# A change to a kernel

A Trainium2 kernel in raw Bass. Each change is traced through the code before it is run; then its result is given, and at the end why.

## The inputs

From the reference program:

~~~python
D_MODEL = 1024
BATCH = 1
SEQ = 1024
DEPTH = 1
DEC_BATCH = 1
DEC_SEQ = 64
PAST_LEN = 1024
CHUNK = 64
N_META = 16
HEAD_DIM = 64
A_HEADS = D_MODEL // HEAD_DIM
A_KV_HEADS = A_HEADS // 8
WINDOW = 128
WIN_CHUNKS = WINDOW // CHUNK
B_HEADS = D_MODEL // HEAD_DIM
B_KV_HEADS = 1
IDX_HEADS = 8
IDX_DIM = 64
TOPK_MAX = 256
Q_BLOCK = 128
INDEX_SCALE = (IDX_HEADS * IDX_DIM) ** -0.5
D_FF = 4 * D_MODEL
META_SLOTS = 2 * A_KV_HEADS + 2 * B_KV_HEADS
SPLIT_SIZES = (A_HEADS * HEAD_DIM, A_KV_HEADS * HEAD_DIM, A_KV_HEADS * HEAD_DIM,
               B_HEADS * HEAD_DIM, B_KV_HEADS * HEAD_DIM, B_KV_HEADS * HEAD_DIM,
               IDX_HEADS * IDX_DIM, IDX_DIM, IDX_HEADS, D_MODEL, D_MODEL)
D_IN = (A_HEADS + 2 * A_KV_HEADS + B_HEADS + 2 * B_KV_HEADS) * HEAD_DIM + IDX_HEADS * IDX_DIM + IDX_DIM + IDX_HEADS + 2 * D_MODEL
EPS = 1e-6
kernel_name = "hybrid_swa_sink_dsa_stream_step"
_drawn_inputs = setup_inputs
def setup_inputs(seed: int = 0) -> dict:
    key = jax.random.key(seed)
    ks = jax.random.split(key, 20)
    f32 = jnp.float32
    win = min(WINDOW, PAST_LEN)
    nrm = lambda k, shape, sc=1.0: jax.random.normal(k, shape, f32) * sc
    gain = lambda k: 1.0 + 0.05 * jax.random.normal(k, (DEPTH, D_MODEL), f32)
    return {
        "x_prompt": nrm(ks[0], (BATCH, SEQ, D_MODEL)),
        "x_sample": nrm(ks[1], (DEC_BATCH, DEC_SEQ, D_MODEL)),
        "cache_k_a": nrm(ks[2], (DEPTH, DEC_BATCH, win, A_KV_HEADS, HEAD_DIM)),
        "cache_v_a": nrm(ks[3], (DEPTH, DEC_BATCH, win, A_KV_HEADS, HEAD_DIM)),
        "cache_k_b": nrm(ks[4], (DEPTH, DEC_BATCH, PAST_LEN, B_KV_HEADS, HEAD_DIM)),
        "cache_v_b": nrm(ks[5], (DEPTH, DEC_BATCH, PAST_LEN, B_KV_HEADS, HEAD_DIM)),
        "cache_ki_b": nrm(ks[6], (DEPTH, DEC_BATCH, PAST_LEN, IDX_DIM)),
        "cache_meta": nrm(ks[7], (DEPTH, DEC_BATCH, N_META, META_SLOTS, HEAD_DIM)),
        "meta_tokens": nrm(ks[8], (N_META, D_MODEL)),
        "g_pre_mix": gain(ks[9]),
        "w_in": nrm(ks[10], (DEPTH, D_MODEL, D_IN), D_MODEL ** -0.5),
        "attn_sinks": nrm(ks[11], (DEPTH, A_HEADS), 0.5),
        "w_o": nrm(ks[12], (DEPTH, D_MODEL, D_MODEL), D_MODEL ** -0.5),
        "g_post_mix": gain(ks[13]),
        "g_pre_mlp": gain(ks[14]),
        "w_up": nrm(ks[15], (DEPTH, D_MODEL, D_FF), D_MODEL ** -0.5),
        "w_down": nrm(ks[16], (DEPTH, D_FF, D_MODEL), D_FF ** -0.5),
        "g_post_mlp": gain(ks[17]),
    }
def setup_inputs(seed=0):
    import zlib
    import numpy as np
    out = dict(_drawn_inputs(seed))
    spreads = {}
    factors = {'attn_sinks': 6.13}
    for name, (base, spread) in spreads.items():
        noise = np.random.default_rng([zlib.crc32(name.encode()), seed]).standard_normal(out[name].shape)
        drawn = base * np.exp(spread * noise) if base else spread * noise
        out[name] = __import__('jax').numpy.asarray(drawn.astype(out[name].dtype))
    for name, factor in factors.items():
        out[name] = (out[name] * factor).astype(out[name].dtype)
    return out
~~~

## The kernel

This version passes the check below. Parts that the changes do not touch are left out, as marked.

~~~python
from contextlib import ExitStack
from dataclasses import dataclass
from itertools import count
from math import prod
import concourse.bass as bass
from concourse import mybir
F32 = mybir.dt.float32
F32R = mybir.dt.float32r
ALU = mybir.AluOpType
ACT = mybir.ActivationFunctionType
P = 128
D = 1024
KT = D // P
# ... lines 14 to 16 left out
CHUNK = 64
N_PROMPT, N_SAMPLE, N_META = 1024, 64, 16
N_QUERY = N_PROMPT + N_SAMPLE
N_TOK = N_QUERY + N_META
TILES = 9
SAMPLE_TILE = 8
# ... lines 23 to 28 left out
RAW, STAGE, BANKS, SCORES = 4, 3, 4, 4
INDEX_SCALE = (IDX_HEADS * HD) ** -0.5
QA, KA, QB, QI, KI, GA, D_IN = 0, 1024, 1280, 2432, 2944, 3016, 5064
KB = 2304
T_COLS = [(KA, 256), (KB, 128), (KI, 72)]
T_WIDTH = sum(n for _, n in T_COLS)
# ... lines 35 to 40 left out
def tile_rows(t):
    return P if t < SAMPLE_TILE else N_SAMPLE
# ... lines 43 to 46 left out
    c["ident"] = sb("ident", [P, P])
# ... lines 48 to 59 left out
    sem = lambda n: top.enter_context(nc.semaphore(n))
# ... lines 61 to 65 left out
X_IN = 4
# ... lines 67 to 74 left out
    col = 0
# ... lines 76 to 79 left out
    first = sum(16 * len(T_COLS) for m in range(n % RAW, min(n + 1, KT), RAW))
# ... lines 81 to 85 left out
        sb = lambda n, s, d=F32: ctx.enter_context(nc.sbuf_tensor(n, s, d))
        sem = lambda n: top.enter_context(nc.semaphore(n))
# ... lines 88 to 90 left out
        squares = sb("squares", [P, D])
        sum_sq = sb("sum_sq", [P, TILES])
# ... lines 93 to 95 left out
        rstd = sb("rstd", [P, TILES])
        newton = sb("newton", [P, TILES])
        gain = sb("gain", [P, D])
# ... lines 99 to 107 left out
        def toks(t):
            return slice(t * P, t * P + tile_tokens(t))
# ... lines 110 to 270 left out
CHUNKS = [(TOKEN_MAJOR, T_COLS)]
# ... lines 272 to 276 left out
TOK_BLOCKS = [(0, 364), (364, 362), (726, 362)]
# ... lines 278 to 302 left out
COL = HD + 1
# ... lines 304 to 315 left out
def place(nc, *specs):
    out, used = {}, 0
    with ExitStack() as ctx:
        for spec in specs:
            if isinstance(spec, int):
                if spec > used:
                    ctx.enter_context(nc.sbuf_tensor(f"left_out{next(PLACED)}", [P, (spec - used) // 4], F32))
# ... lines 323 to 335 left out
    first = [("kp", [P, 2, N_PROMPT], F32R), ("ks", [P, 2, N_QUERY], F32R), ("rel", [P, 2, N_QUERY], F32),
             ("stage", [P, STAGE, 512], F32), ("w_idx", [P, TILES, IDX_HEADS], F32)]
# ... lines 338 to 360 left out
def projection(nc, top, c, b2, ws, kv, raw, ps, w_in, caches, cache_ki_b, attn_sinks, t_scr, q_scr, gate_scr, dist_scr):
    N_CH = len(CHUNKS)
    cache_k_a, cache_v_a, cache_k_b, cache_v_b, cache_meta = caches
    GROUPS = key_groups(kv, raw)
    sem = lambda n: top.enter_context(nc.semaphore(n))
# ... lines 366 to 374 left out
    idx_done, rel_done, weighted, added = sem("p2_idx_done"), sem("p2_rel_done"), sem("p2_weighted"), sem("p2_added")
# ... lines 376 to 381 left out
    kt_turned, kt_hi_done, kt_raw_done, kt_lo_done = (sem(f"p3_k_{n}") for n in ("turned", "hi_done", "raw_done", "lo_done"))
# ... lines 383 to 389 left out
    REVERSED_AT = 512
# ... lines 391 to 394 left out
        first = max(0, 4 * (g - 1))
# ... lines 396 to 399 left out
        at = REVERSED_AT if by_removal(i) else N_META
# ... lines 401 to 408 left out
    K_GROUPS = [(0, 4, P, kp, 0), (4, 4, P, kp, 512), (8, 4, P, ks, 0), (12, 4, P, ks, 512), (16, 1, N_SAMPLE, ks, PAST)]
    with nc.Block() as block:
        @block.sync
        def _(sp):
            def store(ch, g):
                kind, segs = CHUNKS[ch]
                f, t0, n = groups_of(ch)[g]
# ... lines 416 to 418 left out
                if kind == GATE:
                    col = (segs[0][0] - GA) // 2
# ... lines 421 to 458 left out
            def load_first_queries():
                for e in range(2):
                    at = block_in_pair(0, e) * CHUNK
# ... lines 462 to 495 left out
        def _(act):
# ... lines 497 to 505 left out
            def evacuate(ch, g):
                kind, segs = CHUNKS[ch]
                f, t0, n = groups_of(ch)[g]
# ... lines 509 to 512 left out
                dst = stage[:, u % STAGE, :]
# ... lines 514 to 523 left out
            def keys_hi(j):
                _, tiles, n, dst, col = K_GROUPS[j]
# ... lines 526 to 677 left out
        def _(dve):
# ... lines 679 to 683 left out
            for half in range(2):
                rows = slice(half * HD, (half + 1) * HD)
                first = N_PROMPT - 2 * CHUNK + half * HD
                for kind in range(3):
                    at = 0
                    for part in BAND_ORDER[kind]:
# ... lines 690 to 692 left out
                        else:
                            col = first + part * CHUNK
# ... lines 695 to 709 left out
            def ready(i):
# ... lines 711 to 713 left out
                if i == 0:
                    dve.wait_ge(wi_copied, TILES)
                    for h in range(IDX_HEADS):
# ... lines 717 to 719 left out
                        else:
                            dve.wait_ge(added, h)
                            dve.scalar_tensor_tensor(out=work, in0=rel[:r, h % 2, 0:n], scalar=w_idx[:r, t, h:h + 1], in1=work,
                                                     op0=ALU.mult, op1=ALU.add).then_inc(added, 1)
                dve.wait_ge(added, IDX_HEADS * (i + 1))
# ... lines 725 to 768 left out
        def _(pe):
            def group(ch, g):
                kind = CHUNKS[ch][0]
                f, t0, n = groups_of(ch)[g]
# ... lines 773 to 775 left out
                for k in range(KT):
# ... lines 777 to 784 left out
                    for j, (a, b) in enumerate(terms):
                        last = pe.matmul(out, a, b, start=(k == 0 and j == 0), stop=(k == KT - 1 and j == 2))
                last.then_inc(group_done, 1)
            def turn_keys(j):
# ... lines 789 to 793 left out
                for a in range(tiles):
                    last = pe.transpose(ps[:, 4 + j % 2, a * n:(a + 1) * n],
                                        k_raw[:n, first + a, :, :].rearrange("p u d -> p (u d)"), c["ident"][:n, :n])
                last.then_inc(k_turned, 1)
            def turn_attention_keys(j):
# ... lines 799 to 805 left out
                for a in range(group.n):
                    last = pe.transpose(ps[:, 4 + j % 4, a * group.rows:(a + 1) * group.rows],
                                        group.src[:, a].rearrange("p t d -> p (t d)"), c["ident"][0:group.rows, 0:group.rows])
                last.then_inc(kt_turned, 1)
            def index_scores(i, h):
# ... lines 811 to 820 left out
                for n0 in range(0, n, 512):
                    n1 = min(n, n0 + 512)
                    for part in range(2):
                        last = pe.matmul(ps_idx[:r, n0:n1], q_st[:, h, 0:r], keys[:, part, n0:n1],
                                         start=(part == 0), stop=(part == 1))
                last.then_inc(idx_done, 1)
# ... lines 827 to 850 left out
    first = b - 2
# ... lines 852 to 857 left out
class KeyGroup:
# ... lines 859 to 866 left out
    def copies(self, ps, j):
        out = []
        for a, n, times, col, step in self.places:
# ... lines 870 to 873 left out
            dst = [k[:, part, col:col + times * step].rearrange("p (r c) -> p r c", c=step)[:, :, 0:n]
# ... lines 875 to 916 left out
def banded_values(kv, t_scr):
    va, out = kv["v_a_p"], []
    cols_a, meta = slice(T_VA, T_VA + 2 * HD), slice(N_QUERY, N_TOK)
    def window(blocks, col, n, token, done):
        first, count = blocks
        while n:
# ... lines 923 to 929 left out
            col, n, done = col + m, n - m, done + m
    def meta_values(blocks, col):
        (first, count), (tile, row) = blocks, divmod(col, P)
        src = t_scr[meta, cols_a].unsqueeze(1).to_broadcast([N_META, count, 2 * HD])
        out.append((va[row:row + N_META, first:first + 3 * count - 2:3, tile, VALUES], src))
    for blocks in ((2, 5), (3, 5), (4, 4), (0, 1), (1, 1)):
        b = blocks[0]
        kind, skip = band_kind(b)
        at, token = 0, max(b - 2, 0) * CHUNK
# ... lines 939 to 957 left out
    first = P - N_META
# ... lines 959 to 972 left out
PT, QUAD = 4, 4
def attention(nc, top, c, ps, kv, wo_loaded, w_o, q_scr, gate_scr, dist_scr, merged_scr, t_scr, caches, outs):
    with ExitStack() as ctx:
        sem = lambda n: top.enter_context(nc.semaphore(n))
# ... lines 977 to 989 left out
        T_BANK, O_BANK = 3, 6
# ... lines 991 to 1002 left out
        turned, copied_act, copied_dve = sem("p3_turned"), sem("p3_copied_act"), sem("p3_copied_dve")
# ... lines 1004 to 1011 left out
        def block_of(u):
# ... lines 1013 to 1043 left out
        def values(u, j, rows):
# ... lines 1045 to 1048 left out
            cols = slice(p // 4 * COL, p // 4 * COL + COL)
# ... lines 1050 to 1058 left out
        def rows_of(i):
            b = block_in_pair(*BLOCK_ORDER[i])
            return slice(b * CHUNK, (b + 1) * CHUNK)
# ... lines 1062 to 1065 left out
        with nc.Block() as block:
            @block.sync
            def _(sp):
                def load_q(s):
# ... lines 1070 to 1072 left out
                    for e in range(halves(t)):
                        at = block_in_pair(t, e) * CHUNK
                        src = q_scr[branch * D:(branch + 1) * D, at:at + CHUNK].rearrange("(h d) n -> d h n", d=HD)
                        for half in range(2):
                            dst = q_raw[half * HD:(half + 1) * HD, s % 2, :, e * CHUNK:(e + 1) * CHUNK]
                            sp.dma_start(dst, src).then_inc(q_loaded[s % 2], 16)
                def load_dist(i):
# ... lines 1080 to 1084 left out
                    w, at = key_columns(1, b), dist_place(t, e)
                    for half in range(2):
                        sp.dma_start(dist_b[half * HD:(half + 1) * HD, t % 2, at:at + w],
                                     dist_scr[b // 2, b % 2 * CHUNK:b % 2 * CHUNK + CHUNK, 0:w]).then_inc(dist_loaded[t % 2], 16)
                def load_gates(i):
                    if i >= 2:
                        sp.wait_ge(merged_done, i - 1)
                    for half in range(2):
                        dst = gates[half * HD:(half + 1) * HD, i % 2].rearrange("p a n -> p (a n)")
                        sp.dma_start(dst, gate_scr[half, rows_of(i), :]).then_inc(gates_loaded[i % 2], 16)
# ... lines 1095 to 1104 left out
                for dst, src in B_VALUES:
                    sp.dma_start(dst, src).then_inc(b_values_loaded, 16)
# ... lines 1107 to 1114 left out
                for dst, src in SAMPLE_VALUES:
                    sp.dma_start(dst, src).then_inc(s_values_loaded, 16)
                copy = lambda dst, src: sp.dma_start(dst, src).then_inc(kv["stored"], 16)
                tail = slice(N_PROMPT - WINDOW, N_PROMPT)
# ... lines 1119 to 1124 left out
                copy(flat(outs["meta_prompt"]), t_scr[N_QUERY:N_TOK, 0:T_KI])
                copy(outs["k_a_sample"][0, 0, 0:WINDOW - N_SAMPLE], caches[0][0, 0, N_SAMPLE:WINDOW])
                copy(outs["v_a_sample"][0, 0, 0:WINDOW - N_SAMPLE], caches[1][0, 0, N_SAMPLE:WINDOW])
                copy(flat(outs["k_a_sample"])[WINDOW - N_SAMPLE:], t_scr[N_PROMPT:N_QUERY, T_KA:T_KA + 2 * HD])
                copy(flat(outs["v_a_sample"])[WINDOW - N_SAMPLE:], t_scr[N_PROMPT:N_QUERY, T_VA:T_VA + 2 * HD])
                copy(flat(outs["k_b_sample"]), t_scr[N_PROMPT:N_QUERY, T_KB:T_KB + HD])
                copy(flat(outs["v_b_sample"]), t_scr[N_PROMPT:N_QUERY, T_VB:T_VB + HD])
                copy(outs["ki_b_sample"][0, 0], t_scr[N_PROMPT:N_QUERY, T_KI:T_KI + HD])
                for s in range(len(SECTIONS)):
# ... lines 1134 to 1136 left out
                    if branch == 0:
                        mine = [i for i, (t, _) in enumerate(BLOCK_ORDER) if t == j]
# ... lines 1139 to 1155 left out
            def _(pool):
                def split_queries(s):
# ... lines 1158 to 1160 left out
                    st, loaded = queries(slice(0, P), s)
                    pool.tensor_copy(st, loaded).then_inc(q_hi_done, 1)
                    pool.wait_ge(q_hi_done, s)
                    st, loaded = queries(slice(HD, P), s)
# ... lines 1165 to 1173 left out
                def gate_b(i):
# ... lines 1175 to 1177 left out
                    pool.tensor_tensor(merged[:, i % 2], merged[:, i % 2], mixed[:, 1, i % 2], ALU.add).then_inc(merged_done, 1)
                    pool.wait_ge(merged_done, i + 1)
                for n, (dst, value) in enumerate(LATE_SETS):
                    if n:
                        pool.wait_ge(late_rows_set, n)
                    pool.memset(dst, value).then_inc(late_rows_set, 1)
# ... lines 1184 to 1195 left out
            def _(act):
                def copy_out(u):
                    for j, (a, n) in enumerate(groups(u)):
# ... lines 1199 to 1201 left out
                        act.wait_ge(turned, x + 1)
# ... lines 1203 to 1206 left out
                def exp(u):
                    _, branch, e, p = unit(u)
                    w, h = key_columns(branch, block_of(u)) + (branch == 0), e * PAIRS + p
# ... lines 1210 to 1218 left out
            def _(dve):
                def subtract_distance(u):
                    t, branch, e, p = unit(u)
                    b = block_of(u)
# ... lines 1223 to 1225 left out
                    if u >= 3:
                        dve.wait_ge(turned, GROUPS[u - 2])
# ... lines 1228 to 1235 left out
                    for j, (c0, c1) in enumerate(chunks):
# ... lines 1237 to 1242 left out
                        dve.tensor_tensor_reduce(probs[:, u % 3, c0:c1], ps[:, x % 3, 0:c1 - c0], dist[:, c0:c1],
                                                 c["neg_slope"][:, p:p + 1], start, ALU.add, ALU.min, least).then_inc(topped, 1)
                def copy_out(u):
                    for j, (a, n) in enumerate(groups(u)):
# ... lines 1247 to 1249 left out
                        dve.wait_ge(turned, x + 1)
# ... lines 1251 to 1254 left out
                def normalise(q):
# ... lines 1256 to 1258 left out
                    at = sum_column(q)
                    dve.reciprocal(inv[:, q % 2].unsqueeze(2), out_bank(q)[:, :, at:at + 1]).then_inc(inv_ready, 1)
# ... lines 1261 to 1265 left out
                    first = 1 if at == 0 else 0
# ... lines 1267 to 1279 left out
                dve.tensor_tensor(merged[:, i % 2], merged[:, i % 2], mixed[:, 1, i % 2], ALU.add).then_inc(merged_done, 1)
            @block.tensor
            def _(pe):
                def score(u):
# ... lines 1284 to 1290 left out
                    for j, (c0, c1) in enumerate(score_chunks(u)):
# ... lines 1292 to 1294 left out
                        for part in range(2):
                            last = pe.matmul(ps[:, x % 3, 0:c1 - c0], q, k[:, part, k0 + c0:k0 + c1], start=(part == 0),
                                             stop=(part == 1))
                        last.then_inc(scored, 1)
                def turn(u):
                    tiles = tiles_of(u)
                    pe.wait_ge(exped, u + 1)
                    for j, (a, n) in enumerate(groups(u)):
# ... lines 1303 to 1306 left out
                        for b in range(n):
                            col, rows = tiles[a + b]
                            last = pe.transpose(ps[0:rows, T_BANK + x % 3, b * P:(b + 1) * P], probs[:, u % 3, col:col + rows],
                                                c["ident"][:])
                        last.then_inc(turned, 1)
                def weigh_values(u):
# ... lines 1313 to 1327 left out
                    for j, (_, rows) in enumerate(tiles):
                        last = pe.matmul(out_bank(q)[:, a, :], pt[0:rows, u % PT, j, :], values(u, j, rows), start=(j == 0),
                                         stop=(j == len(tiles) - 1))
                    last.then_inc(valued, 1)
# ... lines 1332 to 1340 left out
    sem = lambda n: top.enter_context(nc.semaphore(n))
    return {"stored": sem("p3_kv_stored"), "values_loaded": sem("p3_values_loaded"), "mask_stored": [sem(f"p2_mask_stored{i}") for i in range(SCORES)]}
CH = 256
UP_UNITS = 4
def up_weights(ctx, top, nc, w_up):
    return {"raw": ctx.enter_context(nc.sbuf_tensor("up_raw", [P, UP_UNITS, 2, CH], F32)),
            "src": w_up[0].rearrange("(u k p) f -> u p k f", k=2, p=P),
            "loaded": [top.enter_context(nc.semaphore(f"p5_up_loaded{i}")) for i in range(UP_UNITS)]}
def output_mix(nc, top, c, x2T, ps, weights, wo_raw, up, merged_scr, x_prompt, x_sample, g_post_mix, g_pre_mlp, x1_scr):
# ... lines 1350 to 1352 left out
    with ExitStack() as ctx:
        sb = lambda n, s, d=F32: ctx.enter_context(nc.sbuf_tensor(n, s, d))
        sem = lambda n: top.enter_context(nc.semaphore(n))
        w_hi = sb("wo_hi", [P, KT, D], F32R)
        w_lo = weights[:].rearrange("p (k n) -> p k n", k=KT)
        m_in = sb("m_in", [P, 2, D])
        mT_hi = sb("mT_hi", [P, 2, KT, P], F32R)
        mT_lo = sb("mT_lo", [P, 2, KT, P], F32R)
        x_in = sb("x_in4", [P, 2, D])
        x1 = sb("x1", [P, 2, D])
        x_norm = sb("x_norm4", [P, 2, D])
        squares = sb("squares4", [P, D])
        g_post = sb("g_post", [P, D])
        g_pre = sb("g_pre", [P, D])
        col = {n: sb("p4_" + n, [P, 2 * TILES]) for n in ("sum_sq", "std", "mean_sq", "rstd_0", "rstd", "newton")}
# ... lines 1368 to 1374 left out
        scaled, x1_ready = sem("p4_scaled"), sem("p4_x1_ready")
        x1_stored = [sem("p4_x1_stored0"), sem("p4_x1_stored1")]
        normed, x_turned, x_hi_done, x_lo_done = sem("p4_normed"), sem("p4_x_turned"), sem("p4_x_hi_done"), sem("p4_x_lo_done")
        def toks(t):
            return slice(t * P, t * P + tile_rows(t))
        def unit(n):
            return slice(None), n // 2, slice(512 * (n % 2), 512 * (n % 2) + 512)
# ... lines 1382 to 1385 left out
        with nc.Block() as block:
            @block.sync
            def _(sp):
                def load_merged(t):
                    if t >= 2:
                        sp.wait_ge(m_turned, 2 * t - 2)
                    sp.dma_start(m_in[:tile_rows(t), t % 2, :], merged_scr[toks(t), :]).then_inc(m_loaded[t % 2], 16)
                def load_x(t):
# ... lines 1394 to 1396 left out
                    src = x_prompt[0, toks(t), :] if t < SAMPLE_TILE else x_sample[0]
# ... lines 1398 to 1406 left out
                for t in range(TILES):
# ... lines 1408 to 1410 left out
                    sp.dma_start(x1_scr[toks(t), :], x1[:tile_rows(t), t % 2, :]).then_inc(x1_stored[t % 2], 16)
# ... lines 1412 to 1424 left out
            def _(act):
                def norm_statistics(t, which, src):
                    j, r = 2 * t + which, tile_rows(t)
                    act.activation(squares[:r], src, ACT.Square, accum_out=col["sum_sq"][:r, j:j + 1]).then_inc(squared, 1)
                    act.wait_ge(squared, j + 1)
                    act.activation(col["std"][:r, j:j + 1], col["sum_sq"][:r, j:j + 1], ACT.Sqrt, bias=c["eps"][:r, :],
# ... lines 1431 to 1437 left out
                def normed_hi(t):
                    for g in range(2):
                        act.wait_ge(x_turned, 2 * t + g + 1)
                        act.activation(x2T_hi[:, 4 * g:4 * g + 4, toks(t)], four(2 + g, t), ACT.Copy).then_inc(x_hi_done, 1)
# ... lines 1442 to 1457 left out
            def _(dve):
                def rstd(t, which):
                    j, r = 2 * t + which, tile_rows(t)
                    one = lambda n: col[n][:r, j:j + 1]
                    dve.wait_ge(std_ready, j + 1)
                    dve.reciprocal(one("rstd_0"), one("std")).then_inc(rstd_ready, 1)
                    dve.tensor_scalar(one("mean_sq"), one("sum_sq"), 1.0 / D, EPS, ALU.mult, ALU.add).then_inc(rstd_ready, 1)
                    dve.wait_ge(rstd_ready, 2 * j + 2)
                    refine_rstd(dve, refined, 3 * j, one("rstd"), one("rstd_0"), one("mean_sq"), one("newton"))
                    return one("rstd")
                def merged_lo(t):
                    for g in range(2):
                        dve.wait_ge(m_hi_done, 2 * t + g + 1)
                        at = (slice(None), t % 2, slice(4 * g, 4 * g + 4), slice(0, tile_rows(t)))
                        dve.tensor_tensor(mT_lo[at], four(g, t), mT_hi[at].bitcast(F32), ALU.subtract).then_inc(m_lo_done, 1)
                def normed_lo(t):
                    for g in range(2):
                        dve.wait_ge(x_hi_done, 2 * t + g + 1)
                        at = (slice(None), slice(4 * g, 4 * g + 4), toks(t))
                        dve.tensor_tensor(x2T_lo[at], four(2 + g, t), x2T_hi[at].bitcast(F32), ALU.subtract).then_inc(x_lo_done, 1)
                def scale_product(t):
                    r = tile_rows(t)
                    s = rstd(t, 0)
# ... lines 1481 to 1483 left out
                    dve.scalar_tensor_tensor(out=x1[:r, t % 2, :], in0=product(t), scalar=s, in1=g_post[:r, :],
                                             op0=ALU.mult, op1=ALU.mult).then_inc(scaled, 1)
                    dve.wait_ge(scaled, t + 1)
                    dve.wait_ge(x_loaded[t % 2], 16 * (t // 2 + 1))
                    dve.tensor_tensor(x1[:r, t % 2, :], x1[:r, t % 2, :], x_in[:r, t % 2, :], ALU.add).then_inc(x1_ready, 1)
                def norm_x1(t):
                    r = tile_rows(t)
                    s = rstd(t, 1)
# ... lines 1492 to 1513 left out
            def _(pe):
                def turn_merged(t):
                    pe.wait_ge(m_loaded[t % 2], 16 * (t // 2 + 1))
                    for g in range(2):
                        if t >= 1:
                            pe.wait_ge(m_lo_done, 2 * t + g - 1)
                        for k in range(4):
                            last = pe.transpose(ps[:, g, k * P:k * P + tile_rows(t)],
                                                m_in[:tile_rows(t), t % 2, (4 * g + k) * P:(4 * g + k + 1) * P],
                                                c["ident"][:tile_rows(t), :tile_rows(t)])
                        last.then_inc(m_turned, 1)
                def turn_normed(t):
                    pe.wait_ge(normed, t + 1)
                    for g in range(2):
                        if t >= 1:
                            pe.wait_ge(x_lo_done, 2 * t + g - 1)
                        for k in range(4):
                            last = pe.transpose(ps[:, 2 + g, k * P:k * P + tile_rows(t)],
                                                x_norm[:tile_rows(t), t % 2, (4 * g + k) * P:(4 * g + k + 1) * P],
                                                c["ident"][:tile_rows(t), :tile_rows(t)])
                        last.then_inc(x_turned, 1)
                def multiply(t):
                    r = tile_rows(t)
                    pe.wait_ge(m_lo_done, 2 * t + 2)
                    if t >= 2:
                        pe.wait_ge(scaled, t - 1)
                    for k in range(KT):
                        m_hi, m_lo = mT_hi[:, t % 2, k, 0:r], mT_lo[:, t % 2, k, 0:r]
                        for half in range(2):
# ... lines 1543 to 1547 left out
                            cols = slice(512 * half, 512 * half + 512)
                            for j, (a, b) in enumerate(((m_hi, w_hi), (m_hi, w_lo), (m_lo, w_hi))):
                                last = pe.matmul(product(t)[:, cols], a, b[:, k, cols], start=(k == 0 and j == 0),
                                                 stop=(k == KT - 1 and j == 2))
                    last.then_inc(product_done, 1)
# ... lines 1553 to 1556 left out
                    if t - 1 < TILES:
                        multiply(t - 1)
                    if 0 <= t - 2:
                        turn_normed(t - 2)
def mlp(nc, top, c, x2T, ps, weights, up, w_down, g_post_mlp, x1_scr, y_prompt, y_sample):
    x2T_hi, x2T_lo = x2T
    FT = CH // P
# ... lines 1564 to 1570 stand in the diff
    with ExitStack() as ctx:
        sb = lambda n, s, d=F32: ctx.enter_context(nc.sbuf_tensor(n, s, d))
        sem = lambda n: top.enter_context(nc.semaphore(n))
        up_raw, up_loaded, up_src = up["raw"], up["loaded"], up["src"]
        down_raw = sb("down_raw", [P, DOWN_UNITS, 512])
        size = KT * CH
        quarter = [weights[:, i * size:(i + 1) * size] for i in range(4)]
        up_hi, up_lo = (w.rearrange("p (k n) -> p k n", k=KT) for w in quarter[:2])
        down_hi, down_lo = (w.rearrange("p (k n) -> p k n", k=FT) for w in quarter[2:])
# ... lines 1580 to 1586 stand in the diff
        col = {n: sb("p5_" + n, [P, TILES]) for n in ("sum_sq", "std", "mean_sq", "rstd_0", "rstd", "newton")}
        down_loaded = [sem(f"p5_down_loaded{i}") for i in range(DOWN_UNITS)]
        up_hi_done, up_lo_done = sem("p5_up_hi_done"), sem("p5_up_lo_done")
        down_hi_done, down_lo_done = sem("p5_down_hi_done"), sem("p5_down_lo_done")
        up_done, relu_done, squared_done, hid_hi_done, hid_lo_done = (sem("p5_" + n) for n in ("up_done", "relu_done", "squared_done", "hid_hi_done", "hid_lo_done"))
        down_done, added = sem("p5_down_done"), sem("p5_added")
# ... lines 1593 to 1608 stand in the diff
                    for u in range(UP_UNITS):
                        if all_split:
                            sp.wait_ge(up_lo_done, KT)
                        else:
                            sp.wait_ge(up_lo_done, (j - 1) * KT + (2 * u + 2))
                        sp.dma_start(up_raw[:, u], up_src[u][:, :, bass.ds(j * CH, CH)]).then_inc(up_loaded[u], 16)
                def load_down(j, first):
# ... lines 1616 to 1622 left out
                sp.dma_start(gain[:], g_post_mlp[0:1, :].to_broadcast([P, D])).then_inc(gain_loaded, 16)
                load_up(1, all_split=True)
                load_down(1, False)
                with sp.Fori(2, N_CH) as j:
                    load_up(j)
                    load_down(j, False)
                for t in range(TILES):
                    if t >= 2:
                        sp.wait_ge(y_ready, t - 1)
                    sp.dma_start(x1_in[:tile_rows(t), t % 2, :], x1_scr[toks(t), :]).then_inc(x1_loaded[t % 2], 16)
# ... lines 1633 to 1639 stand in the diff
                    for k in units:
                        pool.wait_ge(up_hi_done, j * KT + (k + 1))
                        pool.tensor_tensor(up_lo[:, k, :], up_raw[:, k // 2, k % 2, :], up_hi[:, k, :].bitcast(F32),
                                           ALU.subtract).then_inc(up_lo_done, 1)
                def split_down_lo(j):
                    for u in range(DOWN_UNITS):
                        f, half = divmod(u, 2)
                        at = (slice(None), f, slice(512 * half, 512 * half + 512))
                        pool.wait_ge(down_hi_done, j * DOWN_UNITS + (u + 1))
                        pool.tensor_tensor(down_lo[at], down_raw[:, u, :], down_hi[at].bitcast(F32), ALU.subtract).then_inc(down_lo_done, 1)
                split_up_lo(0, units=[k for k in range(KT) if k not in FIRST_BY_DVE])
                with pool.Fori(0, N_CH - 1) as j:
                    split_down_lo(j)
                    split_up_lo(j + 1)
                split_down_lo(N_CH - 1)
                pool.wait_ge(down_lo_done, N_CH * DOWN_UNITS)
                for t in range(TILES):
# ... lines 1657 to 1663 stand in the diff
                def split_up_hi(j, first=False):
                    if not first:
                        act.wait_ge(up_done, j * N_UP)
                    for k in range(KT):
                        act.wait_ge(up_loaded[k // 2], (j + 1) * 16)
                        act.activation(up_hi[:, k, :], up_raw[:, k // 2, k % 2, :], ACT.Copy).then_inc(up_hi_done, 1)
                def chunk(j, first=False):
                    for g in range(N_UP + 1):
                        if g < DOWN_UNITS:
                            fd, half = divmod(g, 2)
                            act.wait_ge(down_done, j * N_DOWN)
                            act.wait_ge(down_loaded[g], (j + 1) * 16)
                            act.activation(down_hi[:, fd, 512 * half:512 * half + 512], down_raw[:, g, :], ACT.Copy)\
                               .then_inc(down_hi_done, 1)
                        if g < N_UP:
                            n = UP_GROUPS[g][2]
                            act.wait_ge(up_done, j * N_UP + (g + 1))
                            if g >= 2:
                                act.wait_ge(hid_lo_done, j * N_UP + (g - 1))
                            elif not first:
                                act.wait_ge(hid_lo_done, j * N_UP)
                            act.activation(hidden[:, g % 2, 0:n], ps[:, g % UP_BANKS, 0:n], ACT.Relu).then_inc(relu_done, 1)
                        if g >= 1:
                            f, t0, n = UP_GROUPS[g - 1]
                            act.wait_ge(squared_done, j * N_UP + g)
                            act.activation(hid_hi[:, f, t0:t0 + n], hidden[:, (g - 1) % 2, 0:n], ACT.Copy).then_inc(hid_hi_done, 1)
                split_up_hi(0, first=True)
                chunk(0, first=True)
                with act.Fori(1, N_CH) as j:
                    split_up_hi(j)
# ... lines 1694 to 1701 stand in the diff
            @block.vector
            def _(dve):
                def square_hidden(j):
                    for g in range(N_UP + 1):
                        if g < N_UP:
                            h = hidden[:, g % 2, 0:UP_GROUPS[g][2]]
                            dve.wait_ge(relu_done, j * N_UP + (g + 1))
                            dve.tensor_tensor(h, h, h, ALU.mult).then_inc(squared_done, 1)
                        if g >= 1:
                            f, t0, n = UP_GROUPS[g - 1]
                            dve.wait_ge(hid_hi_done, j * N_UP + g)
# ... lines 1713 to 1726 stand in the diff
                    dve.wait_ge(std_ready, t + 1)
                    dve.reciprocal(one("rstd_0"), one("std")).then_inc(rstd_ready, 1)
# ... lines 1729 to 1735 stand in the diff
                    dve.tensor_tensor(up_lo[:, k, :], up_raw[:, k // 2, k % 2, :], up_hi[:, k, :].bitcast(F32),
                                      ALU.subtract).then_inc(up_lo_done, 1)
                square_hidden(0)
                for g in range(N_DOWN):
                    add_down(0, g, first=True)
                with dve.Fori(1, N_CH - 1) as j:
                    dve.wait_ge(added, j * N_DOWN)
                    square_hidden(j)
                    for g in range(N_DOWN):
                        add_down(j, g)
# ... lines 1746 to 1761 stand in the diff
                            pe.wait_ge(relu_done, j * N_UP + (g - UP_BANKS + 1))
                        elif not first:
                            pe.wait_ge(relu_done, j * N_UP - UP_BANKS + (g + 1))
                        fs = slice(f * P, (f + 1) * P)
                        for k in range(KT):
                            x_hi, x_lo = x2T_hi[:, k, t0:t0 + n], x2T_lo[:, k, t0:t0 + n]
                            for i, (a, b) in enumerate(((up_hi, x_hi), (up_hi, x_lo), (up_lo, x_hi))):
                                last = pe.matmul(ps[:, g % UP_BANKS, 0:n], a[:, k, fs], b, start=(k == 0 and i == 0),
# ... lines 1770 to 1794 stand in the diff
    q_scr = scratch("q_scr", (2 * D + IDX_HEADS * HD, N_QUERY))
    gate_scr = scratch("gate_scr", (2, N_QUERY, D))
    dist_scr = scratch("dist_scr", (TILES, P, N_META + N_QUERY))
    merged_scr = scratch("merged_scr", (N_QUERY, D))
    x1_scr = scratch("x1_scr", (N_QUERY, D))
    caches = [a[n] for n in ("cache_k_a", "cache_v_a", "cache_k_b", "cache_v_b", "cache_meta")]
    with ExitStack() as top:
        c = constants(lambda n, s: top.enter_context(nc.sbuf_tensor(n, s, F32)))
        ps = top.enter_context(nc.psum_tensor("ps", [P, 8, 512], F32))
# ... lines 1804 to 1813 left out
        with ExitStack() as ctx:
            x2T = [ctx.enter_context(nc.sbuf_tensor(n, [P, KT, N_QUERY], F32R)) for n in ("x2T_hi", "x2T_lo")]
# ... lines 1816 to 1842 left out
~~~

## The check

Each version is built for the chip and then run in the instruction-level simulator with its race detector on. The run must end, and the outputs must be finite and agree with the reference within bounds. A version can fail by a data race, a semaphore race, a deadlock, NaN or inf, wrong values, a read of memory that it has not written, or a refusal by the build. The simulator fills memory that was never written with NaN and refuses most reads of bytes that still belong to an earlier tile.

## Change 1, to the kernel above

~~~diff
--- before.py
+++ after.py
@@ -1564,7 +1564,9 @@
     N_CH = D_FF // CH
     DOWN_UNITS = 4
     UP_GROUPS = [(f, t0, n) for f in range(FT) for t0, n in TOK_BLOCKS]
-    DOWN_GROUPS = [(t, half) for t in range(TILES) for half in range(2)]
+    DOWN_GROUPS = [(o, b) for b in range(len(TOK_BLOCKS)) for o in range(KT)]
+    BLOCK_END = [t0 + n for t0, n in TOK_BLOCKS]
+    PER_BLOCK = KT
     N_UP, N_DOWN = len(UP_GROUPS), len(DOWN_GROUPS)
     UP_BANKS = 2
     DOWN_BANKS = 6
@@ -1580,7 +1582,8 @@
         hidden = sb("hidden", [P, 2, 364])
         hid_hi = sb("hid_hi", [P, FT, N_QUERY], F32R)
         hid_lo = sb("hid_lo", [P, FT, N_QUERY], F32R)
-        total = sb("total", [P, TILES, D])
+        total = sb("total", [P, KT, N_QUERY])
+        y = sb("y", [P, 3, D])
         x1_in = sb("x1_in", [P, 2, D])
         squares = sb("squares5", [P, D])
         gain = sb("gain5", [P, D])
@@ -1593,16 +1596,26 @@
         gain_loaded = sem("p5_gain_loaded")
         x1_loaded = [sem("p5_x1_loaded0"), sem("p5_x1_loaded1")]
         sq_done, std_ready, rstd_ready, refined = sem("p5_sq_done"), sem("p5_std_ready"), sem("p5_rstd_ready"), sem("p5_refined")
-        scaled, y_ready, y_stored = sem("p5_scaled"), sem("p5_y_ready"), sem("p5_y_stored")
+        y_turned = sem("p5_y_turned")
+        scaled, y_ready, y_stored = sem("p5_scaled"), sem("p5_y_ready"), [sem(f"p5_y_stored{i}") for i in range(3)]
         def toks(t):
             return slice(t * P, t * P + tile_rows(t))
         FIRST_BY_DVE = range(1, KT, 2)
+        def whole_after(t):
+            return PER_BLOCK * (1 + min(b for b, end in enumerate(BLOCK_END) if t * P + tile_rows(t) <= end))
+        LAST_BANKS = [0 if whole_after(t) < N_DOWN or t == SAMPLE_TILE else 2 * (t % 4) for t in range(TILES)]
+        TURNED_AT = [PER_BLOCK + 2, PER_BLOCK + 6, 2 * PER_BLOCK + 2, 2 * PER_BLOCK + 6] + [N_DOWN] * (TILES - 4)
+        SCALED_AT = [at + 1 if at < N_DOWN else at for at in TURNED_AT]
+        def y_banks(t):
+            return ps[:tile_rows(t), LAST_BANKS[t]:LAST_BANKS[t] + 2, :].rearrange("p b n -> p (b n)")
+        def banks_used_before(t):
+            return max((s for s in range(t) if LAST_BANKS[s] == LAST_BANKS[t]), default=None)
         with nc.Block() as block:
             def store_y(sp, t):
                 r = tile_rows(t)
                 sp.wait_ge(y_ready, t + 1)
                 dst = y_prompt[0, toks(t), :] if t < SAMPLE_TILE else y_sample[0]
-                sp.dma_start(dst, total[:r, t, :]).then_inc(y_stored, 16)
+                sp.dma_start(dst, y[:r, t % 3, :]).then_inc(y_stored[t % 3], 16)
             @block.sync
             def _(sp):
                 def load_up(j, all_split=False):
@@ -1633,7 +1646,8 @@
                     if t >= 1:
                         store_y(sp, t - 1)
                 store_y(sp, TILES - 1)
-                sp.wait_ge(y_stored, 16 * TILES)
+                for i in range(3):
+                    sp.wait_ge(y_stored[i], 16 * (TILES // 3))
             @block.gpsimd
             def _(pool):
                 def split_up_lo(j, units=range(KT)):
@@ -1657,7 +1671,7 @@
                     r = tile_rows(t)
                     pool.wait_ge(scaled, t + 1)
                     pool.wait_ge(x1_loaded[t % 2], 16 * (t // 2 + 1))
-                    pool.tensor_tensor(total[:r, t, :], total[:r, t, :], x1_in[:r, t % 2, :], ALU.add).then_inc(y_ready, 1)
+                    pool.tensor_tensor(y[:r, t % 3, :], y[:r, t % 3, :], x1_in[:r, t % 2, :], ALU.add).then_inc(y_ready, 1)
                     pool.wait_ge(y_ready, t + 1)
             @block.scalar
             def _(act):
@@ -1694,8 +1708,8 @@
                     chunk(j)
                 for t in range(TILES):
                     r = tile_rows(t)
-                    act.wait_ge(added, (N_CH - 1) * N_DOWN + 2 * t + 2)
-                    act.activation(squares[:r], total[:r, t, :], ACT.Square, accum_out=col["sum_sq"][:r, t:t + 1]).then_inc(sq_done, 1)
+                    act.wait_ge(y_turned, t + 1)
+                    act.activation(squares[:r], y_banks(t), ACT.Square, accum_out=col["sum_sq"][:r, t:t + 1]).then_inc(sq_done, 1)
                     act.wait_ge(sq_done, t + 1)
                     act.activation(col["std"][:r, t:t + 1], col["sum_sq"][:r, t:t + 1], ACT.Sqrt, bias=c["eps"][:r, :],
                                    scale=1.0 / D).then_inc(std_ready, 1)
@@ -1713,14 +1727,14 @@
                             dve.tensor_tensor(hid_lo[:, f, t0:t0 + n], hidden[:, (g - 1) % 2, 0:n],
                                               hid_hi[:, f, t0:t0 + n].bitcast(F32), ALU.subtract).then_inc(hid_lo_done, 1)
                 def add_down(j, g, first=False):
-                    t, half = DOWN_GROUPS[g]
-                    r = tile_rows(t)
-                    out = total[:r, t, 512 * half:512 * half + 512]
+                    o, b = DOWN_GROUPS[g]
+                    t0, n = TOK_BLOCKS[b]
+                    out, more = total[:, o, t0:t0 + n], ps[:, UP_BANKS + g % DOWN_BANKS, 0:n]
                     dve.wait_ge(down_done, j * N_DOWN + (g + 1))
                     if first:
-                        dve.tensor_copy(out, ps[:r, UP_BANKS + g % DOWN_BANKS, :]).then_inc(added, 1)
+                        dve.tensor_copy(out, more).then_inc(added, 1)
                         return
-                    dve.tensor_tensor(out, out, ps[:r, UP_BANKS + g % DOWN_BANKS, :], ALU.add).then_inc(added, 1)
+                    dve.tensor_tensor(out, out, more, ALU.add).then_inc(added, 1)
                 def scale_total(t):
                     r = tile_rows(t)
                     one = lambda n: col[n][:r, t:t + 1]
@@ -1729,7 +1743,9 @@
                     dve.tensor_scalar(one("mean_sq"), one("sum_sq"), 1.0 / D, EPS, ALU.mult, ALU.add).then_inc(rstd_ready, 1)
                     dve.wait_ge(rstd_ready, 2 * t + 2)
                     refine_rstd(dve, refined, 3 * t, one("rstd"), one("rstd_0"), one("mean_sq"), one("newton"))
-                    dve.scalar_tensor_tensor(out=total[:r, t, :], in0=total[:r, t, :], scalar=one("rstd"), in1=gain[:r, :],
+                    if t >= 3:
+                        dve.wait_ge(y_stored[t % 3], 16 * (t // 3))
+                    dve.scalar_tensor_tensor(out=y[:r, t % 3, :], in0=y_banks(t), scalar=one("rstd"), in1=gain[:r, :],
                                              op0=ALU.mult, op1=ALU.mult).then_inc(scaled, 1)
                 for k in FIRST_BY_DVE:
                     dve.wait_ge(up_hi_done, k + 1)
@@ -1746,16 +1762,17 @@
                 dve.wait_ge(added, (N_CH - 1) * N_DOWN)
                 square_hidden(N_CH - 1)
                 dve.wait_ge(gain_loaded, 16)
+                for g in range(N_DOWN):
+                    add_down(N_CH - 1, g)
+                    for t in range(TILES):
+                        if g == SCALED_AT[t]:
+                            scale_total(t)
                 for t in range(TILES):
-                    add_down(N_CH - 1, 2 * t)
-                    add_down(N_CH - 1, 2 * t + 1)
-                    if t >= 2:
-                        scale_total(t - 2)
-                scale_total(TILES - 2)
-                scale_total(TILES - 1)
+                    if SCALED_AT[t] >= N_DOWN:
+                        scale_total(t)
             @block.tensor
             def _(pe):
-                def chunk(j, first=False):
+                def chunk(j, first=False, last=False):
                     pe.wait_ge(up_lo_done, (j + 1) * KT)
                     for g, (f, t0, n) in enumerate(UP_GROUPS):
                         if g >= UP_BANKS:
@@ -1770,25 +1787,41 @@
                                                  stop=(k == KT - 1 and i == 2))
                         last.then_inc(up_done, 1)
                     pe.wait_ge(down_lo_done, (j + 1) * DOWN_UNITS)
-                    for g, (t, half) in enumerate(DOWN_GROUPS):
-                        r = tile_rows(t)
-                        block_of = max(b for b, (t0, n) in enumerate(TOK_BLOCKS) if t0 < t * P + r)
-                        if half == 0:
-                            pe.wait_ge(hid_lo_done, j * N_UP + (len(TOK_BLOCKS) * (FT - 1) + block_of + 1))
+                    for g, (o, b) in enumerate(DOWN_GROUPS):
+                        t0, n = TOK_BLOCKS[b]
+                        if o == 0:
+                            pe.wait_ge(hid_lo_done, j * N_UP + (len(TOK_BLOCKS) * (FT - 1) + b + 1))
                         if g >= DOWN_BANKS:
                             pe.wait_ge(added, j * N_DOWN + (g - DOWN_BANKS + 1))
                         elif not first:
                             pe.wait_ge(added, (j - 1) * N_DOWN + (N_DOWN - DOWN_BANKS + g + 1))
-                        cols = slice(512 * half, 512 * half + 512)
+                        cols = slice(o * P, (o + 1) * P)
                         for f in range(FT):
-                            h_hi, h_lo = hid_hi[:, f, toks(t)], hid_lo[:, f, toks(t)]
-                            for i, (a, b) in enumerate(((h_hi, down_hi), (h_hi, down_lo), (h_lo, down_hi))):
-                                last = pe.matmul(ps[:r, UP_BANKS + g % DOWN_BANKS, :], a, b[:, f, cols],
+                            h_hi, h_lo = hid_hi[:, f, t0:t0 + n], hid_lo[:, f, t0:t0 + n]
+                            for i, (a, h) in enumerate(((down_hi, h_hi), (down_hi, h_lo), (down_lo, h_hi))):
+                                more = pe.matmul(ps[:, UP_BANKS + g % DOWN_BANKS, 0:n], a[:, f, cols], h,
                                                  start=(f == 0 and i == 0), stop=(f == FT - 1 and i == 2))
-                        last.then_inc(down_done, 1)
+                        more.then_inc(down_done, 1)
+                        for t in range(TILES):
+                            if last and TURNED_AT[t] == g:
+                                turn_total(t)
+                def turn_total(t):
+                    r = tile_rows(t)
+                    if LAST_BANKS[t] == 0:
+                        pe.wait_ge(relu_done, N_CH * N_UP)
+                    pe.wait_ge(added, (N_CH - 1) * N_DOWN + whole_after(t))
+                    if banks_used_before(t) is not None:
+                        pe.wait_ge(scaled, banks_used_before(t) + 1)
+                    for o in range(KT):
+                        turned = pe.transpose(y_banks(t)[:, o * P:(o + 1) * P], total[:, o, toks(t)], c["ident"][:])
+                    turned.then_inc(y_turned, 1)
                 chunk(0, first=True)
-                with pe.Fori(1, N_CH) as j:
+                with pe.Fori(1, N_CH - 1) as j:
                     chunk(j)
+                chunk(N_CH - 1, last=True)
+                for t in range(TILES):
+                    if TURNED_AT[t] >= N_DOWN:
+                        turn_total(t)
 def streaming_step(nc, a, o):
     scratch = lambda name, shape: nc.dram_tensor(name, shape, F32).ap()
     t_scr = scratch("t_scr", (N_TOK, T_WIDTH))
~~~

### Trace

1. Hunks, in order.
   - Constants: `DOWN_GROUPS` becomes (o, b) pairs, block-major; `BLOCK_END` and `PER_BLOCK = KT` are new.
   - Buffers: `total` becomes [P, KT, N_QUERY]; `y` [P, 3, D] is new.
   - Semaphores and tables: `y_turned`, three `y_stored`; `whole_after`, `LAST_BANKS`, `TURNED_AT`, `SCALED_AT`, `y_banks`, `banks_used_before`; the store reads `y[:r, t % 3]`.
   - SP: the final wait covers three semaphores.
   - Pool: the residual add goes into `y`.
   - ACT: Square reads `y_banks(t)` after `y_turned`.
   - DVE: `add_down` is feature-major; `scale_total` reads PSUM, writes `y`, waits on `y_stored`; the last chunk mixes adds and scales.
   - PE: `chunk` gains a parameter `last`; down matmuls are swapped; `turn_total` transposes `total` into banks; the final chunk is peeled.

2. Numbers. N_CH = 4096/256 = 16, FT = 2, N_UP = 6, N_DOWN = 3 × 8 = 24 (formerly 18). 24 mod 6 = 0, so bank `UP_BANKS + g % DOWN_BANKS` lines up across chunks. `BLOCK_END` = 364, 726, 1088. `whole_after`: t 0 and 1 give 8; t 2 to 4 give 16; t 5 to 8 give 24. `LAST_BANKS` = 0,0,0,0,0,2,4,6,0. `TURNED_AT` = 10,14,18,22,24,24,24,24,24; `SCALED_AT` = 11,15,19,23,24,24,24,24,24.

3. Space. x2T pair 69632, four weight quarters 32768, up_raw 8192, down_raw 8192, hidden 2912, hid pair 17408, total 34816, y 12288, x1_in 8192, squares 4096, gain 4096, columns 216: 202808 bytes per partition. The Trainium skill gives about 208 KiB usable, 212992 bytes. The constants are not all printed, but `ident` is 512 bytes and `neg_slope` and `eps` are column tables; about 10 KB remain for them. No refusal is shown.

4. Operand legality. A down matmul has stationary `a[:, f, cols]` [128,128], moving `h` [128, 364 or 362], output 364 fp32 or fewer: one 2 KiB bank. A transpose takes `total[:, o, toks(t)]` [128, r] with the 128×128 identity to [r,128], all fp32, and columns o*128 never straddle a bank. VectorE takes one PSUM tensor, `y_banks(t)`, beside SBUF `gain`. Legal.

5. `add_down`. Chunk 0 copies every (o, b), so all of `total` is written, 1024 features by 1088 tokens, before the first addition. In chunk 15, `added` ≥ 360 + whole_after(t) covers each block containing tile t: tile 2 (tokens 256 to 383) spans blocks 0 and 1 and waits for 376. Sound.

6. Bank reuse in the intended last chunk. Is bank 0 free when tile 0 is turned? `pe.wait_ge(relu_done, N_CH * N_UP)` asks for 96, after ACT has read every up group of chunk 15. Tiles 1 to 4 wait `scaled` ≥ 1 to 4, and tile 8 waits for 5; `scaled` follows `std_ready`, which follows Square, so both readers are finished. Tiles 5 to 7 use banks 2 to 7 after `added` ≥ 384. No conflict in that design.

7. Order in the intended last chunk. PE turns tile 0 after g = 10; it needs `added` 368, which DVE supplies before group 11. DVE scales tile 0 after adding 11, and PE issues group 11 right after the turn. Tile 1 at g = 14 needs `scaled` 1, supplied after group 11. The same holds at 18/19 and 22/23. `scale_total(3)` waits on `y_stored[0]` ≥ 16, posted by store 0, which SP issues in trip t = 1. Each of the three semaphores ends at 48 = 16 × 3. With turns confined to chunk 15, no cycle appears.

8. What confines the turns to chunk 15? Only `if last and TURNED_AT[t] == g`, with `def chunk(j, first=False, last=False)`. Is `last` still the parameter at that point? Earlier in the same function the up loop runs `last = pe.matmul(ps[:, g % UP_BANKS, 0:n], a[:, k, fs], b, ...` followed by `last.then_inc(up_done, 1)`. Both are unchanged lines. The diff renamed the down result to `more` and named the transpose's result `turned`, but the up loop still assigns the name `last`.

9. Consequence by hand. In `chunk(0, first=True)`, `last` starts False. After six up groups it holds the instruction object of the final up matmul, a Python object on which `.then_inc` is called; such an object is true in a test unless its class says otherwise, and nothing printed says so. No line sets it back. At g = 10, `TURNED_AT[0] == 10`, so `turn_total(0)` is emitted inside chunk 0. `turn_total` is bound by then, since `chunk(0, first=True)` comes after its definition.

10. The emitted stream in chunk 0. PE has issued up groups 0 to 5 and down groups 0 to 10, then reaches `pe.wait_ge(relu_done, N_CH * N_UP)`, that is `relu_done` ≥ 96. Can ACT get there while PE stands? Each chunk gives six increments: chunk 0 brings `relu_done` to 6. For trip j = 1, `split_up_hi(1)` needs `up_done` ≥ 6 and passes; then `chunk(1)` at g = 0 waits `act.wait_ge(down_done, j * N_DOWN)` = 24, while `down_done` is stuck at 11. The first Relu of chunk 1 would also need `up_done` ≥ 7. So `relu_done` stays at 6.

11. The other engines. DVE in `add_down(0, 11)` waits `down_done` ≥ 12 and gets 11. SP and Pool feed PE only through weights and cannot raise `relu_done`; its printed increments are ACT's Relu alone. PE waits on ACT, ACT waits on PE: a closed cycle on every schedule. The second condition, `added` ≥ 368 in chunk 0, could not be met there either.

12. Weighing. The bank, store and scale logic of the intended design closes in steps 5 to 7, and the space sum leaves room. The fault in steps 8 to 11 is certain and met in the first MLP chunk, before any turned data could be wrong or race. The forecast is a hang, found at build or in simulation: PE waiting for `relu_done` 96 at value 6.

Verdict before the run: it deadlocks (chance of passing: 3 in 100).

### Result

The version deadlocked.

~~~text
DeadlockException: Deadlock detected!
simulate(): machine quiescent with 18 timeline(s) still parked — deadlock:
  core 0 I-15966: parked on SemWait { wait: SyncWait { sync_type: semaphore, id: 220, ant_name: Some("p5_down_hi_done"), wait_mode: sem_ge_reg, wait_value: None, wait_reg: Some("Pool_tmp_15963") }, receive_overhead_ns: 35 }
  core 0 I-16151: parked on SemWait { wait: SyncWait { sync_type: semaphore, id: 227, ant_name: Some("p5_down_done"), wait_mode: sem_ge_reg, wait_value: None, wait_reg: Some("Activation_tmp_16148") }, receive_overhead_ns: 4 }
  core 0 I-16299: parked on SemWait { wait: SyncWait { sync_type: semaphore, id: 227, ant_name: Some("p5_down_done"), wait_mode: sem_ge_imm, wait_value: Some(12), wait_reg: None }, receive_overhead_ns: 7 }
[cut]
~~~

## Trying a fix

Steps 8 to 11 found it: the immediate `p5_down_done` wait for 12 is VectorE's `add_down(0, 11)`; the register waits name Pool on `p5_down_hi_done` and Activation on `p5_down_done`. TensorE's line is cut. Renaming the parameter `final` leaves the up loop's `last` harmless.

~~~diff
--- before.py
+++ after.py
@@ -1773,5 +1773,5 @@
             @block.tensor
             def _(pe):
-                def chunk(j, first=False, last=False):
+                def chunk(j, first=False, final=False):
                     pe.wait_ge(up_lo_done, (j + 1) * KT)
                     for g, (f, t0, n) in enumerate(UP_GROUPS):
@@ -1804,5 +1804,5 @@
                         more.then_inc(down_done, 1)
                         for t in range(TILES):
-                            if last and TURNED_AT[t] == g:
+                            if final and TURNED_AT[t] == g:
                                 turn_total(t)
                 def turn_total(t):
@@ -1819,5 +1819,5 @@
                 with pe.Fori(1, N_CH - 1) as j:
                     chunk(j)
-                chunk(N_CH - 1, last=True)
+                chunk(N_CH - 1, final=True)
                 for t in range(TILES):
                     if TURNED_AT[t] >= N_DOWN:
~~~

`final` is never reassigned, so chunks 0 to 14 emit no turn and chunk 15 emits four, at groups 10, 14, 18 and 22; the other five follow it. No semaphore count or buffer changes. `relu_done` can then reach 96, and `added` 368. The risk is a fault in the tail that the early hang kept from running: bank reuse, `y` slots or transposed values. Recounting those waits shows none, so a pass is likely. Chance of passing: 90 in 100.

The patched version passed the check.

The run confirms that with the flag renamed, the build fits, every wait is met and the check passes; the patched version was not run on a chip. The patch cures the fault: turns are now emitted only in and after the last chunk. It adds no wait and gives up no overlap or part of the change. The up loop's `last` can stay, since no printed test in `chunk` reads it as a flag.

## Why change 1 failed

The rule is Python's rebinding of a name, so it comes from the code: a parameter is a local name, and an assignment in the body replaces the caller's value for every later test. Before the change `last` only held the newest matmul for `.then_inc`; no line tested it, so its reuse was harmless. A chip would hang too (not run): these waits cannot be met, and the Trainium skill's page on debugging hangs lists an unsatisfiable set of semaphore waits as a usual cause.

The trace in hindsight. The verdict was right, for the right cause. Steps 8 to 11 decided it, above all step 8's question whether `last` is still the parameter.

The result settles step 9's remark that the object is true "unless its class says otherwise": the printed waits fit a turn emitted in chunk 0, and the patched version, which changes only the flag's name, passes. Step 3 rests partly on constants left out; the pass settles that the build has room. The same pass bears out steps 5 to 7 under the simulator and race detector, though not for the chip.

To carry over. When a change adds a parameter to a kernel function, check whether any line in that body assigns the same name before the parameter is read, and what each call then emits.
